# Macaron transformer block with pooling and forget-gate attention mixer, fp32

A Trainium2 kernel in Tile, and a series of changes to it. Each change is traced through the code, then its result is given.

Outside the attention core, activations stay transposed: channels lie on partitions and the 272 tokens (16 meta plus 256) run along the free axis, in sixteen slices `h[k]`. The code first collects `items`, weight steps made by `W` and other steps made by `C`, and `run` then emits them in order, with weight loads up to six steps ahead on `nc.sync` and weight splits up to two steps ahead. Each weight tile is split by ScalarE and VectorE into an F32R high part and a remainder, and `mm3` forms three TensorE products in PSUM, from which ScalarE and VectorE evacuate the sums. The first feed-forward, the mixer (pooling and forget-gate attention), the output projection and the second feed-forward follow one another and update `h` in place. Dependencies recorded from tile reads and writes order the engines, and a slot of a tag is reused once the earlier tile's last access is done.

## The reference

~~~python
import jax, jax.numpy as jnp
from jax import lax
import numpy as np
D_MODEL = 2048
BATCH = 1
SEQ = 256
DEPTH = 1
CHUNK = 64
N_META = 16
D_MIX = D_MODEL
D_POOL = D_MIX // 2
POOL_WINDOWS = (2, 4, 8, 16)
N_POOL_GROUPS = len(POOL_WINDOWS)
POOL_GROUP = D_POOL // N_POOL_GROUPS
D_ATT = D_MIX - D_POOL
HEAD_DIM = 128
N_HEADS = D_ATT // HEAD_DIM
D_IN = D_POOL + 3 * D_ATT + N_HEADS
D_FF = ((8 * D_MODEL // 3 + 255) // 256) * 256
Q_BLOCK = 128
EPS = 1e-6
kernel_name = "hymba_pool_fox_macaron_block"
def rmsnorm(x, g):
    xf = x.astype(jnp.float32)
    y = xf * lax.rsqrt(jnp.mean(xf * xf, axis=-1, keepdims=True) + EPS)
    return (y * g.astype(jnp.float32)).astype(x.dtype)
def swiglu(x, w_gate, w_up, w_down):
    return (jax.nn.silu(x @ w_gate) * (x @ w_up)) @ w_down
def pool_mixer(p, pool_w, pool_scale):
    B, L, _ = p.shape
    pg = p.reshape(B, L, N_POOL_GROUPS, POOL_GROUP)
    c = jnp.cumsum(pg.astype(jnp.float32), axis=1)
    c = jnp.pad(c, ((0, 0), (1, 0), (0, 0), (0, 0)))
    win = jnp.array(POOL_WINDOWS, dtype=jnp.int32)
    end = jnp.arange(1, L + 1, dtype=jnp.int32)[:, None]
    start = jnp.maximum(end - win[None, :], 0)
    gidx = jnp.arange(N_POOL_GROUPS, dtype=jnp.int32)[None, :]
    window_sum = c[:, end, gidx] - c[:, start, gidx]
    count = (end - start).astype(jnp.float32)[None, :, :, None]
    pooled = (window_sum / count - pg.astype(jnp.float32)).astype(p.dtype)
    mixed = jnp.einsum('blgc,gcd->blgd', pooled, pool_w)
    return mixed.reshape(B, L, D_POOL) * pool_scale
def fox_attention(q, k, v, log_f):
    B, L, H, Dh = q.shape
    scale = 1.0 / np.sqrt(Dh).astype(np.float32)
    cum = jnp.cumsum(log_f, axis=-1)
    n_blocks = -(-L // Q_BLOCK)
    Lp = n_blocks * Q_BLOCK
    qp = jnp.pad(q, ((0, 0), (0, Lp - L), (0, 0), (0, 0)))
    cqp = jnp.pad(cum, ((0, 0), (0, 0), (0, Lp - L)))
    qb = qp.reshape(B, n_blocks, Q_BLOCK, H, Dh).transpose(1, 0, 2, 3, 4)
    cqb = cqp.reshape(B, H, n_blocks, Q_BLOCK).transpose(2, 0, 1, 3)
    kpos = jnp.arange(L, dtype=jnp.int32)
    def one_block(args):
        qi, cqi, bi = args
        qpos = bi * Q_BLOCK + jnp.arange(Q_BLOCK, dtype=jnp.int32)
        s = jnp.einsum('bqhd,bkhd->bhqk', qi, k).astype(jnp.float32) * scale
        s = s + (cqi[:, :, :, None] - cum[:, :, None, :])
        s = jnp.where(qpos[:, None] >= kpos[None, :], s, -jnp.inf)
        pr = jax.nn.softmax(s, axis=-1)
        return jnp.einsum('bhqk,bkhd->bqhd', pr.astype(v.dtype), v)
    out = lax.map(one_block, (qb, cqb, jnp.arange(n_blocks, dtype=jnp.int32)))
    out = out.transpose(1, 0, 2, 3, 4).reshape(B, Lp, H * Dh)
    return out[:, :L]
def setup_inputs(seed: int = 0) -> dict:
    key = jax.random.key(seed)
    ks = jax.random.split(key, 20)
    f32 = jnp.float32
    def nrm(k, shape, s):
        return jax.random.normal(k, shape, f32) * s
    def gain(k, shape):
        return 1.0 + 0.05 * jax.random.normal(k, shape, f32)
    return {
        "x": jax.random.normal(ks[0], (BATCH, SEQ, D_MODEL), f32),
        "meta_tokens": nrm(ks[1], (N_META, D_MODEL), 1.0),
        "ffn1_norm": gain(ks[2], (DEPTH, D_MODEL)),
        "ffn1_w_gate": nrm(ks[3], (DEPTH, D_MODEL, D_FF), D_MODEL ** -0.5),
        "ffn1_w_up": nrm(ks[4], (DEPTH, D_MODEL, D_FF), D_MODEL ** -0.5),
        "ffn1_w_down": nrm(ks[5], (DEPTH, D_FF, D_MODEL), D_FF ** -0.5),
        "mix_norm": gain(ks[6], (DEPTH, D_MODEL)),
        "w_in": nrm(ks[7], (DEPTH, D_MODEL, D_IN), D_MODEL ** -0.5),
        "b_forget": jax.random.uniform(ks[8], (DEPTH, N_HEADS), f32, minval=1.0, maxval=5.0),
        "q_norm": gain(ks[9], (DEPTH, HEAD_DIM)),
        "k_norm": gain(ks[10], (DEPTH, HEAD_DIM)),
        "pool_w": nrm(ks[11], (DEPTH, N_POOL_GROUPS, POOL_GROUP, POOL_GROUP), POOL_GROUP ** -0.5),
        "pool_scale": 1.0 + 0.1 * jax.random.normal(ks[12], (DEPTH, D_POOL), f32),
        "w_out": nrm(ks[13], (DEPTH, D_MIX, D_MODEL), D_MIX ** -0.5),
        "ffn2_norm": gain(ks[14], (DEPTH, D_MODEL)),
        "ffn2_w_gate": nrm(ks[15], (DEPTH, D_MODEL, D_FF), D_MODEL ** -0.5),
        "ffn2_w_up": nrm(ks[16], (DEPTH, D_MODEL, D_FF), D_MODEL ** -0.5),
        "ffn2_w_down": nrm(ks[17], (DEPTH, D_FF, D_MODEL), D_FF ** -0.5),
    }
def reference(x, meta_tokens, ffn1_norm, ffn1_w_gate, ffn1_w_up, ffn1_w_down, mix_norm, w_in,
              b_forget, q_norm, k_norm, pool_w, pool_scale, w_out, ffn2_norm, ffn2_w_gate,
              ffn2_w_up, ffn2_w_down):
    B = x.shape[0]
    meta = jnp.broadcast_to(meta_tokens[None].astype(x.dtype), (B, N_META, D_MODEL))
    h = jnp.concatenate([meta, x], axis=1)
    L = h.shape[1]
    for i in range(DEPTH):
        h = h + 0.5 * swiglu(rmsnorm(h, ffn1_norm[i]), ffn1_w_gate[i], ffn1_w_up[i], ffn1_w_down[i])
        u = rmsnorm(h, mix_norm[i])
        z = u @ w_in[i]
        o = D_POOL
        p = z[..., :o]
        q = z[..., o:o + D_ATT].reshape(B, L, N_HEADS, HEAD_DIM)
        k = z[..., o + D_ATT:o + 2 * D_ATT].reshape(B, L, N_HEADS, HEAD_DIM)
        v = z[..., o + 2 * D_ATT:o + 3 * D_ATT].reshape(B, L, N_HEADS, HEAD_DIM)
        f_logit = z[..., o + 3 * D_ATT:]
        pool_out = pool_mixer(p, pool_w[i], pool_scale[i])
        q = rmsnorm(q, q_norm[i])
        k = rmsnorm(k, k_norm[i])
        log_f = jax.nn.log_sigmoid(f_logit.astype(jnp.float32) + b_forget[i].astype(jnp.float32))
        att_out = fox_attention(q, k, v, log_f.transpose(0, 2, 1))
        mix = jnp.concatenate([pool_out, att_out.astype(pool_out.dtype)], axis=-1)
        h = h + mix @ w_out[i]
        h = h + 0.5 * swiglu(rmsnorm(h, ffn2_norm[i]), ffn2_w_gate[i], ffn2_w_up[i], ffn2_w_down[i])
    return h[:, N_META:]
_drawn_inputs = setup_inputs
def setup_inputs(seed=0):
    import zlib
    import numpy as np
    out = dict(_drawn_inputs(seed))
    spreads = {}
    factors = {'q_norm': 6.121, 'k_norm': 6.045, 'ffn2_norm': 3.357}
    for name, (base, spread) in spreads.items():
        noise = np.random.default_rng([zlib.crc32(name.encode()), seed]).standard_normal(out[name].shape)
        drawn = base * np.exp(spread * noise) if base else spread * noise
        out[name] = __import__('jax').numpy.asarray(drawn.astype(out[name].dtype))
    for name, factor in factors.items():
        out[name] = (out[name] * factor).astype(out[name].dtype)
    return out
~~~

## The kernel

This version passes the check below.

~~~python
from contextlib import ExitStack
import concourse.bass as bass
import concourse.tile as tile
from concourse import mybir
from concourse._compat import with_exitstack
from concourse.masks import make_causal_mask, make_identity
F32 = mybir.dt.float32
F32R = mybir.dt.float32r
BF16 = mybir.dt.bfloat16
AF = mybir.ActivationFunctionType
ALU = mybir.AluOpType
P = 128
D = 2048
ND = D // P
FF = 5632
NF = FF // P
META = 16
SEQ = 256
L = META + SEQ
NH = 8
EPS = 1e-6
HALF = 8
THIRDS = ((0, 16), (16, 32), (32, 44))
WINDOWS = (2, 4, 8, 16)
G1, GM, G2, GQ, GK, PSC, BF = 0, 16, 32, 48, 49, 50, 58
NPAR = 64
@with_exitstack
def hymba_block(ctx: ExitStack, tc: tile.TileContext, t, out: bass.AP):
    nc = tc.nc
    const = ctx.enter_context(tc.tile_pool(name="const", bufs=1))
    rawp = ctx.enter_context(tc.tile_pool(name="rawp", bufs=7))
    hip = ctx.enter_context(tc.tile_pool(name="hip", bufs=4))
    lop = ctx.enter_context(tc.tile_pool(name="lop", bufs=4))
    actp = ctx.enter_context(tc.tile_pool(name="actp", bufs=1))
    tmp = ctx.enter_context(tc.tile_pool(name="tmp", bufs=2))
    tmp1 = ctx.enter_context(tc.tile_pool(name="tmp1", bufs=1))
    psa = ctx.enter_context(tc.tile_pool(name="psa", bufs=4, space=bass.MemoryType.PSUM))
    psb = ctx.enter_context(tc.tile_pool(name="psb", bufs=4, space=bass.MemoryType.PSUM))
    def ps_a(name):
        return psa.tile([P, 512], F32, tag="a", name=name)
    def ps_b(name):
        return psb.tile([P, 512], F32, tag="b", name=name)
    par = const.tile([P, NPAR], F32, tag="par", name="par")
    nc.scalar.dma_start(out=par, in_=t["par"])
    ones = const.tile([P, P], F32, tag="ones", name="ones")
    nc.vector.memset(ones, 1.0)
    ident = const.tile([P, P], F32, tag="ident", name="ident")
    make_identity(nc, ident)
    identb = const.tile([P, P], BF16, tag="identb", name="identb")
    make_identity(nc, identb)
    maskb = const.tile([P, P], BF16, tag="maskb", name="maskb")
    make_causal_mask(nc, maskb, mask_val=-1e30)
    nc.scalar.preload_act_table_set("natural_log_exp_and_others")
    h = []
    for q4 in range(4):
        hq = const.tile([P, 4, L], F32, tag=f"h{q4}", name=f"h{q4}")
        nc.scalar.dma_start(out=hq, in_=t["h0"][:, 4 * q4 : 4 * q4 + 4, :])
        h += [hq[:, i, :] for i in range(4)]
    def split(src, n, tag, scale=None, name=""):
        hi = actp.tile([P, L], F32R, tag=f"{tag}h", name=f"{name}h")
        lo = actp.tile([P, L], F32R, tag=f"{tag}l", name=f"{name}l")
        if scale is None:
            nc.scalar.copy(hi[:, :n], src)
            nc.vector.tensor_tensor(
                out=lo[:, :n], in0=src, in1=hi[:, :n].bitcast(F32), op=ALU.subtract
            )
        else:
            nc.scalar.activation(hi[:, :n], src, AF.Copy, scale=scale)
            nc.vector.scalar_tensor_tensor(
                out=lo[:, :n], in0=src, scalar=scale, in1=hi[:, :n].bitcast(F32),
                op0=ALU.mult, op1=ALU.subtract,
            )
        return hi[:, :n], lo[:, :n]
    class Norm:
        def __init__(self, name, off):
            self.name, self.off, self.n, self.acc = name, off, L - off, None
            self.R = tmp1.tile([P, L], F32, tag="R", name=f"R_{name}")[:, : self.n]
        def add(self, i):
            sq = tmp.tile([P, L], F32, tag="sq", name=f"sq_{self.name}{i}")[:, : self.n]
            if self.acc is None:
                self.acc = tmp1.tile([P, L], F32, tag="acc", name=f"acc_{self.name}")[:, : self.n]
                nc.scalar.activation(self.acc, h[i][:, self.off :], AF.Square)
            else:
                nc.scalar.activation(sq, h[i][:, self.off :], AF.Square)
                nc.vector.tensor_add(self.acc, self.acc, sq)
        def finish(self):
            ps = ps_b(f"ps_{self.name}")[:, : self.n]
            nc.tensor.matmul(ps, ones, self.acc, start=True, stop=True)
            v = tmp1.tile([P, L], F32, tag="nv", name=f"v_{self.name}")[:, : self.n]
            nc.vector.tensor_scalar(v, ps, 1.0 / D, EPS, op0=ALU.mult, op1=ALU.add)
            rsqrt(self.R, v, self.n, self.name)
    def rsqrt(out_, v, n, name):
        y = tmp1.tile([P, 2 * L], F32, tag="ry", name=f"ry_{name}")[:, :n]
        s = tmp1.tile([P, 2 * L], F32, tag="rs", name=f"rs_{name}")[:, :n]
        nc.scalar.activation(y, v, AF.Ln)
        nc.scalar.activation(y, y, AF.Exp, scale=-0.5)
        nc.vector.tensor_mul(s, y, y)
        nc.vector.scalar_tensor_tensor(out=s, in0=s, scalar=-0.5, in1=v, op0=ALU.mult, op1=ALU.mult)
        nc.vector.scalar_tensor_tensor(out=out_, in0=s, scalar=1.5, in1=y, op0=ALU.add, op1=ALU.mult)
    items = []
    def W(src, nk, fn):
        items.append(("w", src, nk, fn))
    def C(fn):
        items.append(("c", None, 0, fn))
    def mm3(ps, whl, x, k, first, last):
        wh, wl = whl[0][:, k, :], whl[1][:, k, :]
        nc.tensor.matmul(ps, wh, x[0], start=first, stop=False)
        nc.tensor.matmul(ps, wh, x[1], start=False, stop=False)
        nc.tensor.matmul(ps, wl, x[0], start=False, stop=last)
    def run(items):
        DMA_AHEAD, SPLIT_AHEAD = 6, 2
        ws = [i for i, it in enumerate(items) if it[0] == "w"]
        raws, splits = {}, {}
        st = {"d": 0, "s": 0}
        def do_dma():
            n = st["d"]
            _, src, nk, _ = items[ws[n]]
            raw = rawp.tile([P, HALF, P], F32, tag="raw", name=f"raw{n}")[:, :nk, :]
            nc.sync.dma_start(out=raw, in_=src)
            raws[n] = raw
            st["d"] += 1
        def do_split():
            n = st["s"]
            nk = items[ws[n]][2]
            raw = raws.pop(n)
            hi = hip.tile([P, HALF, P], F32R, tag="hi", name=f"hi{n}")[:, :nk, :]
            lo = lop.tile([P, HALF, P], F32R, tag="lo", name=f"lo{n}")[:, :nk, :]
            nc.scalar.copy(hi, raw)
            nc.vector.tensor_tensor(out=lo, in0=raw, in1=hi.bitcast(F32), op=ALU.subtract)
            splits[n] = (hi, lo)
            st["s"] += 1
        n = 0
        for kind, _, _, fn in items:
            if kind == "c":
                fn()
                continue
            while st["d"] < min(n + 1 + DMA_AHEAD, len(ws)):
                do_dma()
            while st["s"] < min(n + 1 + SPLIT_AHEAD, len(ws)):
                do_split()
            fn(splits.pop(n))
            n += 1
    def ffn(name, wgu, wd, x, norm, off, after):
        T = L - off
        g = {}
        def gate_up(j):
            units = ((0, 4), (4, 8), (8, 12), (12, 16)) if name == "f1" and j == 0 else ((0, 8), (8, 16))
            pss = {}
            def start():
                pss[0] = ps_a(f"{name}g{j}")[:, :T]
                pss[1] = ps_b(f"{name}u{j}")[:, :T]
            C(start)
            for lo_, hi_ in units:
                for w in range(2):
                    def mul(whl, w=w, lo_=lo_, hi_=hi_):
                        for k in range(lo_, hi_):
                            mm3(pss[w], whl, x[k], k - lo_, k == 0, k == ND - 1)
                    hf = lo_ // HALF
                    W(wgu[j, w, hf, :, lo_ - hf * HALF : hi_ - hf * HALF, :], hi_ - lo_, mul)
            def evac():
                a = tmp.tile([P, L], F32, tag="ea", name=f"{name}a{j}")[:, :T]
                b = tmp.tile([P, L], F32, tag="eb", name=f"{name}b{j}")[:, :T]
                nc.vector.tensor_mul(a, pss[0], norm.R)
                nc.scalar.activation(a, a, AF.Silu)
                nc.vector.tensor_mul(b, pss[1], norm.R)
                nc.vector.tensor_mul(b, b, a)
                g[j] = split(b, T, f"g{j % 16}", name=f"{name}s{j}")
            return evac
        def down(d, third):
            f0, f1 = THIRDS[third]
            pss = {}
            for s in range(f0, f1, HALF):
                nk = min(HALF, f1 - s)
                def mul(whl, s=s, nk=nk):
                    if s == f0:
                        pss[0] = ps_a(f"{name}d{third}_{d}")[:, :T]
                    for k in range(s, s + nk):
                        mm3(pss[0], whl, g[k], k - s, k == f0, k == f1 - 1)
                W(wd[s // HALF, d, :, :nk, :], nk, mul)
            def evac():
                nc.vector.scalar_tensor_tensor(
                    out=h[d][:, off:], in0=pss[0], scalar=0.5, in1=h[d][:, off:],
                    op0=ALU.mult, op1=ALU.add,
                )
                if third == len(THIRDS) - 1:
                    after(d)
            C(evac)
        for third, (f0, f1) in enumerate(THIRDS):
            for j in range(f0, f1):
                evac = gate_up(j)
                if j == 0:
                    C(norm.finish)
                C(evac)
            for d in range(ND):
                down(d, third)
    x1 = {}
    norm1 = Norm("n1", 0)
    def prep1(k):
        x1[k] = split(h[k], L, f"x{k}", scale=par[:, G1 + k : G1 + k + 1], name=f"x1_{k}")
    for k in range(ND):
        prep1(k)
    for k in range(ND):
        C(lambda k=k: norm1.add(k))
    x2 = {}
    nm = {}
    def after1(d):
        if d == 0:
            nm["mix"] = Norm("nm", 0)
        nm["mix"].add(d)
        x2[d] = split(h[d], L, f"x{d}", scale=par[:, GM + d : GM + d + 1], name=f"x2_{d}")
    ffn("f1", t["wgu1"], t["wd1"], x1, norm1, 0, after1)
    cu = {}
    heads = [dict() for _ in range(NH)]
    mix = {}
    def in_tile(j, evac):
        pss = {}
        for hf in range(2):
            def mul(whl, hf=hf):
                if hf == 0:
                    pss[0] = ps_a(f"z{j}")[:, :L]
                for k in range(HALF):
                    kk = hf * HALF + k
                    mm3(pss[0], whl, x2[kk], k, kk == 0, kk == ND - 1)
            W(t["win"][j, hf], HALF, mul)
        C(lambda: evac(pss[0]))
    def forget(ps):
        R = nm["mix"].R
        x, e, d, p = (tmp1.tile([NH, L], F32, tag=f"f_{n}", name=f"f_{n}") for n in "xedp")
        nc.vector.tensor_mul(x, ps[:NH, :], R[:NH, :])
        nc.vector.tensor_scalar_add(x, x, par[:NH, BF : BF + 1])
        nc.scalar.activation(e, x, AF.Abs)
        nc.scalar.activation(e, e, AF.Exp, scale=-1.0)
        nc.vector.tensor_scalar_add(d, e, 2.0)
        nc.vector.reciprocal(d, d)
        nc.vector.tensor_mul(e, e, d)
        nc.vector.tensor_mul(d, e, e)
        nc.vector.tensor_scalar_mul(p, d, 1.0 / 17)
        for c in (15, 13, 11, 9, 7, 5, 3):
            nc.vector.scalar_tensor_tensor(
                out=p, in0=p, scalar=1.0 / c, in1=d, op0=ALU.add, op1=ALU.mult
            )
        nc.vector.scalar_tensor_tensor(out=p, in0=p, scalar=1.0, in1=e, op0=ALU.add, op1=ALU.mult)
        nc.vector.tensor_scalar_min(x, x, 0.0)
        nc.vector.scalar_tensor_tensor(out=x, in0=p, scalar=-2.0, in1=x, op0=ALU.mult, op1=ALU.add)
        nc.vector.memset(p, 1.0)
        nc.vector.tensor_tensor_scan(
            out=d, data0=p, data1=x, initial=0.0, op0=ALU.mult, op1=ALU.add
        )
        nc.vector.tensor_scalar_mul(e, d, -1.0)
        cu["q"] = tmp1.tile([P, 2, L], F32, tag="cuq", name="cuq")
        cu["k"] = tmp1.tile([P, 2, L], F32, tag="cuk", name="cuk")
        nc.vector.memset(cu["q"], 1.0)
        nc.vector.memset(cu["k"], 1.0)
        for hd in range(NH):
            r, pl = 32 * (hd % 4), hd // 4
            nc.gpsimd.dma_start(out=cu["q"][r + 1 : r + 2, pl, :], in_=d[hd : hd + 1, :])
            nc.gpsimd.dma_start(out=cu["k"][r : r + 1, pl, :], in_=e[hd : hd + 1, :])
    def evac_kqv(hd, what):
        def f(ps):
            H = heads[hd]
            R = nm["mix"].R
            o = META if what == "q" else 0
            z = tmp.tile([P, L], F32, tag=f"z{what}", name=f"z{what}{hd}")[:, o:]
            nc.vector.tensor_mul(z, ps[:, o:], R[:, o:])
            H[what] = z
            if what != "v":
                if "sq" not in H:
                    H["sq"] = tmp.tile([P, L + SEQ], F32, tag="sqkq", name=f"sqkq{hd}", bufs=1)
                part = slice(0, L) if what == "k" else slice(L, L + SEQ)
                nc.scalar.activation(H["sq"][:, part], z, AF.Square)
        return f
    gqs = const.tile([P, 1], F32, tag="gqs", name="gqs")
    nc.vector.tensor_scalar_mul(gqs, par[:, GQ : GQ + 1], 1.0 / (P ** 0.5))
    def st_norm(hd):
        H = heads[hd]
        n = L + SEQ
        v = tmp1.tile([P, 2 * L], F32, tag="nvkq", name=f"nvkq{hd}")[:, :n]
        for part in (slice(0, L), slice(L, n)):
            m = part.stop - part.start
            ps = ps_b(f"nkq{hd}_{part.start}")[:, :m]
            nc.tensor.matmul(ps, ones, H["sq"][:, part], start=True, stop=True)
            nc.vector.tensor_scalar(v[:, part], ps, 1.0 / P, EPS, op0=ALU.mult, op1=ALU.add)
        r = tmp1.tile([P, 2 * L], F32, tag="rkq", name=f"rkq{hd}")[:, :n]
        rsqrt(r, v, n, f"kq{hd}")
        for what, part, g in (("k", slice(0, L), par[:, GK : GK + 1]), ("q", slice(L, n), gqs)):
            nc.vector.scalar_tensor_tensor(
                out=H[what], in0=H[what], scalar=g, in1=r[:, part], op0=ALU.mult, op1=ALU.mult
            )
    KB = ((0, META), (META, P + META), (P + META, L))
    def st_vt(hd):
        H = heads[hd]
        ps = ps_b(f"vt{hd}")
        vt = tmp.tile([P, 3, P], F32, tag="vt", name=f"vt{hd}")
        for b, (k0, k1) in enumerate(KB):
            if b == 0:
                nc.tensor.matmul(ps[:META, :P], H["v"][:, k0:k1], ident, start=True, stop=True)
            else:
                nc.tensor.transpose(ps[:, b * P : b * P + P], H["v"][:, k0:k1], ident)
        nc.scalar.copy(vt[:META, 0, :], ps[:META, :P])
        nc.scalar.copy(vt[:, 1:3, :], ps[:, P : 3 * P].rearrange("p (b d) -> p b d", d=P))
        H["vt"] = vt
    QB = ((0, P, P + META, 0), (P, 2 * P, L, P + META))
    SW = P + META + L
    def st_qk(hd):
        H = heads[hd]
        ps = ps_b(f"s{hd}")
        for q0, q1, nk, s0 in QB:
            o = ps[:, s0 : s0 + nk]
            nc.tensor.matmul(o, H["q"][:, q0:q1], H["k"][:, :nk], start=True, stop=False)
            r, pl = 32 * (hd % 4), hd // 4
            nc.tensor.matmul(
                o, cu["q"][r : r + 2, pl, META + q0 : META + q1], cu["k"][r : r + 2, pl, :nk],
                start=False, stop=False,
            )
            nc.tensor.matmul(o[:, nk - P :], identb, maskb, start=False, stop=True)
        pr = tmp.tile([P, SW], F32, tag="pr", name=f"pr{hd}")
        st = tmp.tile([P, 8], F32, tag="st", name=f"st{hd}")
        for b, (q0, q1, nk, s0) in enumerate(QB):
            o = ps[:, s0 : s0 + nk]
            mx, sm = st[:, b : b + 1], st[:, 2 + b : 3 + b]
            nc.vector.tensor_reduce(out=mx, in_=o, axis=mybir.AxisListType.X, op=ALU.max, negate=True)
            nc.scalar.activation(pr[:, s0 : s0 + nk], o, AF.Exp, bias=mx, accum_out=sm)
        nc.vector.reciprocal(st[:, 4:6], st[:, 2:4])
        for b, (q0, q1, nk, s0) in enumerate(QB):
            nc.vector.tensor_scalar_mul(
                pr[:, s0 : s0 + nk], pr[:, s0 : s0 + nk], st[:, 4 + b : 5 + b]
            )
        H["pr"] = pr
    def st_pt(hd):
        H = heads[hd]
        pr = H["pr"]
        ps1, ps0 = ps_b(f"pt1_{hd}"), ps_b(f"pt0_{hd}")
        a, b = QB[0][3], QB[1][3]
        nc.tensor.matmul(ps0[:META, 0:P], pr[:, a : a + META], ident, start=True, stop=True)
        nc.tensor.matmul(ps0[:META, P : 2 * P], pr[:, b : b + META], ident, start=True, stop=True)
        nc.tensor.transpose(ps1[:, 0:P], pr[:, a + META : a + META + P], ident)
        nc.tensor.transpose(ps1[:, P : 2 * P], pr[:, b + META : b + META + P], ident)
        nc.tensor.transpose(ps1[:, 2 * P : 3 * P], pr[:, b + META + P : b + L], ident)
        pt0 = tmp.tile([META, 2 * P], F32, tag="pt0", name=f"pt0s_{hd}")
        pt1 = tmp.tile([P, 3 * P], F32, tag="pt1", name=f"pt1s_{hd}")
        nc.scalar.copy(pt0, ps0[:META, : 2 * P])
        nc.vector.tensor_copy(pt1, ps1[:, : 3 * P])
        H["pt"] = (pt0, pt1)
    def st_pv(hd):
        H = heads[hd]
        pt0, pt1 = H["pt"]
        vt = H["vt"]
        ps = ps_b(f"o{hd}")[:, :SEQ]
        nc.tensor.matmul(ps, vt[:META, 0, :], pt0, start=True, stop=False)
        nc.tensor.matmul(ps, vt[:, 1, :], pt1[:, : 2 * P], start=False, stop=False)
        nc.tensor.matmul(ps[:, P:], vt[:, 2, :], pt1[:, 2 * P :], start=False, stop=True)
        mix[NH + hd] = split(ps, SEQ, f"g{NH + hd}", name=f"mix{NH + hd}")
    pooled = {}
    def evac_pool(c):
        def f(ps):
            R = nm["mix"].R
            p0 = tmp.tile([P, L], F32, tag="pz", name=f"pz{c}")
            nc.vector.tensor_mul(p0, ps, R)
            w = WINDOWS[c // 2]
            s, step = p0, 1
            while step < w:
                s2 = tmp.tile([P, L], F32, tag="pw", name=f"pw{c}_{step}")
                a = 2 * step - 1
                nc.vector.tensor_add(s2[:, a:], s[:, a:], s[:, a - step : L - step])
                s, step = s2, 2 * step
            m = tmp.tile([P, SEQ], F32, tag="pm", name=f"pm{c}")
            nc.vector.scalar_tensor_tensor(
                out=m, in0=s[:, META:], scalar=1.0 / w, in1=p0[:, META:], op0=ALU.mult, op1=ALU.subtract
            )
            pooled[c] = split(m, SEQ, f"pl{c % 4}", name=f"pl{c}")
        return f
    def pool_mix(half):
        def mul(whl):
            for gi in range(2):
                gr = 2 * half + gi
                for dt in range(2):
                    ps = ps_b(f"pmx{gr}_{dt}")[:, :SEQ]
                    for ct in range(2):
                        mm3(ps, whl, pooled[2 * gr + ct], gi * 4 + ct * 2 + dt, ct == 0, ct == 1)
                    d = 2 * gr + dt
                    mix[d] = split(ps, SEQ, f"g{d}", scale=par[:, PSC + d : PSC + d + 1], name=f"mix{d}")
        return mul
    at = {}
    def later(slot, fn, *a):
        at.setdefault(slot, []).append(lambda: fn(*a))
    for hd in range(NH):
        b = 3 * hd + 3
        later(b, st_norm, hd)
        later(b + 1, st_vt, hd)
        later(b + 2, st_qk, hd)
        later(b + 4, st_pt, hd)
        later(b + 5, st_pv, hd)
    slot = 0
    order = [(32, forget)]
    for hd in range(NH):
        order += [(16 + hd, evac_kqv(hd, "k")), (8 + hd, evac_kqv(hd, "q")), (24 + hd, evac_kqv(hd, "v"))]
    order += [(c, evac_pool(c)) for c in range(6)]
    tail = [(c, evac_pool(c)) for c in (6, 7)]
    for n, (j, ev) in enumerate(order):
        in_tile(j, (lambda ps, ev=ev, n=n: (nm["mix"].finish() if n == 0 else None, ev(ps))))
        for fn in at.get(n, ()):
            C(fn)
    W(t["pw"][0], HALF, pool_mix(0))
    for j, ev in tail:
        in_tile(j, ev)
    for s in sorted(at):
        if s >= len(order):
            for fn in at[s]:
                C(fn)
    x3 = {}
    wps = {}
    def out_half(d, hf):
        def mul(whl):
            if hf == 0:
                wps[d] = ps_a(f"wo{d}")[:, :SEQ]
            for k in range(HALF):
                src = mix[NH + k] if hf == 0 else mix[k]
                mm3(wps[d], whl, src, k, hf == 0 and k == 0, hf == 1 and k == HALF - 1)
        W(t["wout"][d, hf], HALF, mul)
    def out_evac(d):
        def f():
            nc.vector.tensor_add(h[d][:, META:], wps[d], h[d][:, META:])
            if d == 0:
                nm["f2"] = Norm("n2", META)
            nm["f2"].add(d)
            x3[d] = split(
                h[d][:, META:], SEQ, f"x{d}", scale=par[:, G2 + d : G2 + d + 1], name=f"x3_{d}"
            )
        C(f)
    out_half(0, 0)
    W(t["pw"][1], HALF, pool_mix(1))
    out_half(1, 0)
    out_half(0, 1)
    out_evac(0)
    out_half(1, 1)
    out_evac(1)
    for d in range(2, ND):
        out_half(d, 0)
        out_half(d, 1)
        out_evac(d)
    class Late:
        @property
        def R(self):
            return nm["f2"].R
        def finish(self):
            nm["f2"].finish()
    def after2(d):
        nc.scalar.dma_start(out=out[d], in_=h[d][:, META:])
    ffn("f2", t["wgu2"], t["wd2"], x3, Late(), META, after2)
    run(items)
def _tiles(w):
    k, n = w.shape
    return w.reshape(k // P // HALF, HALF, P, n // P, P).transpose(3, 0, 2, 1, 4)
def kernel(**inputs):
    import numpy as np
    import concourse.bacc as bacc
    from concourse.bass_utils import run_bass_kernel_spmd
    f = {k: np.asarray(v) for k, v in inputs.items()}
    arrays = {}
    h0 = np.concatenate([f["meta_tokens"], f["x"][0]], axis=0)
    arrays["h0"] = h0.T.reshape(ND, P, L).transpose(1, 0, 2)
    for i, n in ((1, "ffn1"), (2, "ffn2")):
        gu = [_tiles(f[f"{n}_w_{w}"][0]) for w in ("gate", "up")]
        arrays[f"wgu{i}"] = np.stack(gu, axis=1)
        wd = f[f"{n}_w_down"][0]
        wd = np.concatenate([wd, np.zeros((4 * P, D), wd.dtype)], axis=0)
        arrays[f"wd{i}"] = wd.reshape(6, HALF, P, ND, P).transpose(0, 3, 2, 1, 4)
    win = f["w_in"][0]
    win = np.concatenate([win, np.zeros((D, P - NH), win.dtype)], axis=1)
    arrays["win"] = _tiles(win)
    arrays["wout"] = _tiles(f["w_out"][0])[:, ::-1]
    pw = f["pool_w"][0].reshape(2, 2, 2, P, 2, P)
    arrays["pw"] = pw.transpose(0, 3, 1, 2, 4, 5).reshape(2, P, HALF, P)
    par = np.zeros((P, NPAR), np.float32)
    for c, n in ((G1, "ffn1_norm"), (GM, "mix_norm"), (G2, "ffn2_norm")):
        par[:, c : c + ND] = f[n][0].reshape(ND, P).T
    par[:, GQ] = f["q_norm"][0]
    par[:, GK] = f["k_norm"][0]
    par[:, PSC : PSC + 8] = f["pool_scale"][0].reshape(8, P).T
    par[:NH, BF] = f["b_forget"][0]
    arrays["par"] = par
    nc = bacc.Bacc("TRN2", target_bir_lowering=False, num_devices=1)
    ins, t = {}, {}
    for n, a in arrays.items():
        a = np.ascontiguousarray(a)
        ins[f"in_{n}"] = a
        t[n] = nc.dram_tensor(f"in_{n}", a.shape, F32, kind="ExternalInput").ap()
    out = nc.dram_tensor("out_0", (ND, P, SEQ), F32, kind="ExternalOutput").ap()
    with tile.TileContext(nc) as tc:
        hymba_block(tc, t, out)
    r = run_bass_kernel_spmd(nc, [ins], core_ids=[0])
    o = r.results[0]["out_0"]
    return np.ascontiguousarray(o.reshape(D, SEQ).T)[None]
~~~

## The check

Each version is built for the chip and then run in the instruction-level simulator with its race detector on. The run must end, and the outputs must be finite and agree with the reference within bounds. A version can fail by a data race (a PSUM bank conflict among them), a semaphore race, a deadlock, NaN or inf, wrong values, a read of memory that it has not written, or a refusal by the build. The simulator fills memory that was never written with NaN and refuses most reads of bytes that still belong to an earlier tile. Tile gives a tile its slot at its first write; tiles of one tag take their slots in the order in which the code first writes them, while other ready work may be reordered; a deadlock over slots is found when the kernel is built.

## Change 1, to the kernel above

~~~diff
--- before.py
+++ after.py
@@ -41,7 +41,13 @@
     def ps_b(name):
         return psb.tile([P, 512], F32, tag="b", name=name)
     par = const.tile([P, NPAR], F32, tag="par", name="par")
-    nc.scalar.dma_start(out=par, in_=t["par"])
+    nc.sync.dma_start(out=par, in_=t["par"])
+    zero = tmp.tile([P, L], F32, tag="ea", name="zero")
+    nc.vector.memset(zero, 0.0)
+    zero = zero.bitcast(BF16)
+    warm = ps_a("warm")
+    for _ in range(20):
+        nc.tensor.matmul(warm, zero[:, :P], zero[:, :512], start=True, stop=True)
     ones = const.tile([P, P], F32, tag="ones", name="ones")
     nc.vector.memset(ones, 1.0)
     ident = const.tile([P, P], F32, tag="ident", name="ident")
~~~

The change moves the `par` load to the `nc.sync` queue and adds a zeroed tile under tag `ea`, viewed as BF16, which feeds twenty matmuls into a PSUM tile `warm` that nothing reads. Two things are to be checked: whether the BF16 view `zero[:, :512]` lies wholly in bytes the memset wrote, and whether `zero` and `warm` give back their `ea` and `a` slots to later tiles.

`zero` is declared `[P, L]` in F32 with L = 272, so it has 1,088 bytes per partition, and `nc.vector.memset(zero, 0.0)` writes all of them. The bitcast names the same bytes as 544 two-byte columns. `zero[:, :512]` covers the first 1,024 bytes and `zero[:, :P]` the first 256. Both operands therefore lie in written bytes, and a zero F32 word is two zero BF16 values.

Tag `ea` has two slots of `[P, L]` F32, and `zero` takes the first without enlarging the tag. Its last reader is the twentieth matmul, which needs only the memset and the bank of `warm`. Tag `a` has four one-bank slots, and `warm` fills one with 512 F32 columns. Its last access is the same matmul, so the slot comes free although nothing reads it.

Later tiles in that bank begin with `start=True`, which, as the Trainium skill's page "PSUM — Partial Sum Buffer" states, overwrites instead of adding. The readers of `par` depend on its one DMA, whichever queue issues it.

Verdict: it passes the check.

Result: the version passed the check.

## Change 2, to the kernel above

~~~diff
--- before.py
+++ after.py
@@ -54,7 +54,10 @@
     h = []
     for q4 in range(4):
         hq = const.tile([P, 4, L], F32, tag=f"h{q4}", name=f"h{q4}")
-        nc.scalar.dma_start(out=hq, in_=t["h0"][:, 4 * q4 : 4 * q4 + 4, :])
+        for k0 in (0, 2):
+            nc.scalar.dma_start(
+                out=hq[:, k0 : k0 + 2, :], in_=t["h0"][:, 4 * q4 + k0 : 4 * q4 + k0 + 2, :]
+            )
         h += [hq[:, i, :] for i in range(4)]
     def split(src, n, tag, scale=None, name=""):
         hi = actp.tile([P, L], F32R, tag=f"{tag}h", name=f"{name}h")
@@ -144,14 +147,21 @@
         T = L - off
         g = {}
         def gate_up(j):
-            units = ((0, 4), (4, 8), (8, 12), (12, 16)) if name == "f1" and j == 0 else ((0, 8), (8, 16))
+            first = name == "f1" and j == 0
+            units = ((0, 2), (2, 4), (4, 8), (8, 12), (12, 16)) if first else ((0, 8), (8, 16))
             pss = {}
             def start():
                 pss[0] = ps_a(f"{name}g{j}")[:, :T]
                 pss[1] = ps_b(f"{name}u{j}")[:, :T]
             C(start)
             for lo_, hi_ in units:
+                if first:
+                    for k in range(lo_, hi_):
+                        C(lambda k=k: prep1(k))
                 for w in range(2):
+                    if name == "f1" and j == 1:
+                        for k in range(2 * lo_ // 2 + 4 * w, 2 * lo_ // 2 + 4 * w + 4):
+                            C(lambda k=k: norm.add(k))
                     def mul(whl, w=w, lo_=lo_, hi_=hi_):
                         for k in range(lo_, hi_):
                             mm3(pss[w], whl, x[k], k - lo_, k == 0, k == ND - 1)
@@ -185,11 +195,19 @@
                 if third == len(THIRDS) - 1:
                     after(d)
             C(evac)
+        held = None
+        held_j = 1 if name == "f1" else 0
         for third, (f0, f1) in enumerate(THIRDS):
             for j in range(f0, f1):
                 evac = gate_up(j)
-                if j == 0:
+                if j == 0 and name == "f1":
+                    held = evac
+                    continue
+                if j == held_j:
                     C(norm.finish)
+                if held is not None:
+                    C(held)
+                    held = None
                 C(evac)
             for d in range(ND):
                 down(d, third)
@@ -197,10 +215,6 @@
     norm1 = Norm("n1", 0)
     def prep1(k):
         x1[k] = split(h[k], L, f"x{k}", scale=par[:, G1 + k : G1 + k + 1], name=f"x1_{k}")
-    for k in range(ND):
-        prep1(k)
-    for k in range(ND):
-        C(lambda k=k: norm1.add(k))
     x2 = {}
     nm = {}
     def after1(d):
~~~

The change halves each `h0` load, moves `prep1` and `norm.add` into the item list around the first two gate/up tiles, and holds the first `evac` until after the second tile. Two things are to be checked: whether `norm1.acc` takes each `h[k]` exactly once before `norm.finish`, and whether each `x1[k]` is made before the matmuls that read it, with `pss` still held for the delayed `evac`.

For `j == 1` the units are (0, 8) and (8, 16). `range(2 * lo_ // 2 + 4 * w, 2 * lo_ // 2 + 4 * w + 4)` yields 0–3 and 4–7 for `lo_` 0, then 8–11 and 12–15 for `lo_` 8. That makes sixteen `norm.add(k)` items, and the old loop that queued them is deleted. `C(norm.finish)` is queued at `j == held_j`, after all of tile 1. The first `down` that rewrites `h` comes after tile 15. `acc` therefore holds each square once. For `f2`, `held_j` is 0, so its finish follows its own tile 0.

In tile 0 each of the five units queues `prep1(k)` for its own range ahead of its two weight items. The ranges cover 0–15, and `mul` looks up `x[k]` only when it runs. The eight two-slice loads of `h` stand before `run` in the code.

The held evacuation follows `norm.finish`, so `norm.R` is written. Until then f1g0 and f1g1 hold two of four `a` slots, and f1u0, f1u1 and the norm's `ps` hold three of four `b` slots. `C(start)` of tile 2 stands after both evacuations.

Verdict: it passes the check.

Result: the version passed the check.

## Change 3, on top of change 2

~~~diff
--- before.py
+++ after.py
@@ -41,7 +41,13 @@
     def ps_b(name):
         return psb.tile([P, 512], F32, tag="b", name=name)
     par = const.tile([P, NPAR], F32, tag="par", name="par")
-    nc.scalar.dma_start(out=par, in_=t["par"])
+    nc.sync.dma_start(out=par, in_=t["par"])
+    zero = tmp.tile([P, L], F32, tag="ea", name="zero")
+    nc.vector.memset(zero, 0.0)
+    zero = zero.bitcast(BF16)
+    warm = ps_a("warm")
+    for _ in range(20):
+        nc.tensor.matmul(warm, zero[:, :P], zero[:, :512], start=True, stop=True)
     ones = const.tile([P, P], F32, tag="ones", name="ones")
     nc.vector.memset(ones, 1.0)
     ident = const.tile([P, P], F32, tag="ident", name="ident")
@@ -51,14 +57,13 @@
     maskb = const.tile([P, P], BF16, tag="maskb", name="maskb")
     make_causal_mask(nc, maskb, mask_val=-1e30)
     nc.scalar.preload_act_table_set("natural_log_exp_and_others")
-    h = []
-    for q4 in range(4):
-        hq = const.tile([P, 4, L], F32, tag=f"h{q4}", name=f"h{q4}")
-        for k0 in (0, 2):
-            nc.scalar.dma_start(
-                out=hq[:, k0 : k0 + 2, :], in_=t["h0"][:, 4 * q4 + k0 : 4 * q4 + k0 + 2, :]
-            )
-        h += [hq[:, i, :] for i in range(4)]
+    hs = [const.tile([P, 4, L], F32, tag=f"h{q}", name=f"h{q}") for q in range(4)]
+    h = [hs[k // 4][:, k % 4, :] for k in range(ND)]
+    FIRST = ((0, 2), (2, 4), (4, 8), (8, 12), (12, 16))
+    def load_h(k0, k1):
+        nc.sync.dma_start(
+            out=hs[k0 // 4][:, k0 % 4 : k0 % 4 + k1 - k0, :], in_=t["h0"][:, k0:k1, :]
+        )
     def split(src, n, tag, scale=None, name=""):
         hi = actp.tile([P, L], F32R, tag=f"{tag}h", name=f"{name}h")
         lo = actp.tile([P, L], F32R, tag=f"{tag}l", name=f"{name}l")
@@ -118,6 +123,8 @@
         def do_dma():
             n = st["d"]
             _, src, nk, _ = items[ws[n]]
+            if n % 2 == 0 and n < 2 * len(FIRST):
+                load_h(*FIRST[n // 2])
             raw = rawp.tile([P, HALF, P], F32, tag="raw", name=f"raw{n}")[:, :nk, :]
             nc.sync.dma_start(out=raw, in_=src)
             raws[n] = raw
@@ -134,6 +141,8 @@
             st["s"] += 1
         n = 0
         for kind, _, _, fn in items:
+            while st["d"] < min(n + 1 + DMA_AHEAD, len(ws)):
+                do_dma()
             if kind == "c":
                 fn()
                 continue
@@ -148,7 +157,7 @@
         g = {}
         def gate_up(j):
             first = name == "f1" and j == 0
-            units = ((0, 2), (2, 4), (4, 8), (8, 12), (12, 16)) if first else ((0, 8), (8, 16))
+            units = FIRST if first else ((0, 8), (8, 16))
             pss = {}
             def start():
                 pss[0] = ps_a(f"{name}g{j}")[:, :T]
~~~

The change adds `warm` matmuls, moves the `par` and `h0` loads to `nc.sync`, issues `load_h` from inside `do_dma`, and runs the DMA loop before every item. Two things are to be checked: whether each `load_h` is issued before the `prep1` that reads its part of `hs`, and whether the earlier `raw` loads never need a slot whose releasing split comes later in the code.

`do_dma` calls `load_h(*FIRST[n // 2])` for loads 0, 2, 4, 6 and 8, so load 2u brings the range of unit u. Unit u's `prep1` items run when `run` has `n` = 2u, because each earlier unit holds two weight items. The loop at the top of every item has by then brought `st["d"]` to 2u + 7, past load 2u. Even the first item, `C(start)`, issues loads 0 to 6 before any `prep1`. Each reader of `hs` thus comes after its writer in the code and waits for that DMA's completion; the Trainium skill's page "DMA: Bandwidth & Descriptors" states that the completion semaphore, not the queue, shows that data has landed.

At counter `n` the newest load is n + 6, and with seven slots it reuses the slot of load n − 1. The previous weight item emitted splits up to n + 1, so split n − 1 already stands in the code. Five `raw` tiles are then outstanding, and seven at `n` = 0. Split 0, which load 7 waits for, needs nothing from a later `load_h`, so the `nc.sync` queue closes no circle.

Verdict: it passes the check.

Result: the version passed the check.

## Change 4, on top of change 3

~~~diff
--- before.py
+++ after.py
@@ -41,13 +41,7 @@
     def ps_b(name):
         return psb.tile([P, 512], F32, tag="b", name=name)
     par = const.tile([P, NPAR], F32, tag="par", name="par")
-    nc.sync.dma_start(out=par, in_=t["par"])
-    zero = tmp.tile([P, L], F32, tag="ea", name="zero")
-    nc.vector.memset(zero, 0.0)
-    zero = zero.bitcast(BF16)
-    warm = ps_a("warm")
-    for _ in range(20):
-        nc.tensor.matmul(warm, zero[:, :P], zero[:, :512], start=True, stop=True)
+    nc.scalar.dma_start(out=par, in_=t["par"])
     ones = const.tile([P, P], F32, tag="ones", name="ones")
     nc.vector.memset(ones, 1.0)
     ident = const.tile([P, P], F32, tag="ident", name="ident")
@@ -146,9 +140,7 @@
             if kind == "c":
                 fn()
                 continue
-            while st["d"] < min(n + 1 + DMA_AHEAD, len(ws)):
-                do_dma()
-            while st["s"] < min(n + 1 + SPLIT_AHEAD, len(ws)):
+            while st["s"] < min(n + 1 + (SPLIT_AHEAD if n > 8 else 1), len(ws)):
                 do_split()
             fn(splits.pop(n))
             n += 1
~~~

The change removes the `warm` matmuls, returns the `par` load to `nc.scalar`, drops the second DMA loop in `run`, and lowers the split lookahead to one for early weight items. Two things are to be checked: whether the remaining DMA loop fills `raws` before every `do_split` that pops it, and whether the seven `raw` slots suffice when fewer splits have been emitted.

The loop that remains, `while st["d"] < min(n + 1 + DMA_AHEAD, len(ws)):`, runs before every item, weight items included. When a weight item reaches the split loop, `st["d"]` is n + 7, so loads 0 to n + 6 are in `raws` or already popped. The split loop goes to n + 2 entries while `n` is at most 8 and to n + 3 afterwards, with the same cap `len(ws)`. Every `raws.pop(n)` therefore finds its load. `load_h` sits in `do_dma`, and unit u's `prep1` runs at `n` = 2u, when load 2u is long issued.

At counter `n` from 1 to 9, earlier items have emitted n + 1 splits, so the top loop leaves six `raw` tiles outstanding, and seven at `n` = 0. Load n + 6 takes the slot of load n − 1, whose split is already emitted. From `n` = 10 five are outstanding.

Nothing read `warm`, so its removal only frees an `a` slot and an `ea` slot earlier. `par` keeps one writer, which every reader waits for.

Verdict: it passes the check.

Result: the version passed the check.

## Change 5, to the kernel above

~~~diff
--- before.py
+++ after.py
@@ -225,36 +225,41 @@
         C(lambda: evac(pss[0]))
     def forget(ps):
         R = nm["mix"].R
-        x, e, d, p = (tmp1.tile([NH, L], F32, tag=f"f_{n}", name=f"f_{n}") for n in "xedp")
-        nc.vector.tensor_mul(x, ps[:NH, :], R[:NH, :])
-        nc.vector.tensor_scalar_add(x, x, par[:NH, BF : BF + 1])
-        nc.scalar.activation(e, x, AF.Abs)
-        nc.scalar.activation(e, e, AF.Exp, scale=-1.0)
-        nc.vector.tensor_scalar_add(d, e, 2.0)
-        nc.vector.reciprocal(d, d)
-        nc.vector.tensor_mul(e, e, d)
-        nc.vector.tensor_mul(d, e, e)
-        nc.vector.tensor_scalar_mul(p, d, 1.0 / 17)
+        v = {}
+        for nm_ in ("x", "e", "d", "t", "t2", "p", "cum", "neg"):
+            v[nm_] = tmp1.tile([NH, L], F32, tag=f"f_{nm_}", name=f"f_{nm_}")
+        onesf = tmp1.tile([NH, L], F32, tag="f_ones", name="f_ones")
+        nc.vector.memset(onesf, 1.0)
+        nc.vector.tensor_mul(v["x"], ps[:NH, :], R[:NH, :])
+        nc.vector.tensor_scalar_add(v["x"], v["x"], par[:NH, BF : BF + 1])
+        nc.scalar.activation(v["e"], v["x"], AF.Abs)
+        nc.scalar.activation(v["e"], v["e"], AF.Exp, scale=-1.0)
+        nc.vector.tensor_scalar_add(v["d"], v["e"], 2.0)
+        nc.vector.reciprocal(v["d"], v["d"])
+        nc.vector.tensor_mul(v["t"], v["e"], v["d"])
+        nc.vector.tensor_mul(v["t2"], v["t"], v["t"])
+        nc.vector.tensor_scalar_mul(v["p"], v["t2"], 1.0 / 17)
         for c in (15, 13, 11, 9, 7, 5, 3):
             nc.vector.scalar_tensor_tensor(
-                out=p, in0=p, scalar=1.0 / c, in1=d, op0=ALU.add, op1=ALU.mult
-            )
-        nc.vector.scalar_tensor_tensor(out=p, in0=p, scalar=1.0, in1=e, op0=ALU.add, op1=ALU.mult)
-        nc.vector.tensor_scalar_min(x, x, 0.0)
-        nc.vector.scalar_tensor_tensor(out=x, in0=p, scalar=-2.0, in1=x, op0=ALU.mult, op1=ALU.add)
-        nc.vector.memset(p, 1.0)
+                out=v["p"], in0=v["p"], scalar=1.0 / c, in1=v["t2"], op0=ALU.add, op1=ALU.mult
+            )
+        nc.vector.scalar_tensor_tensor(
+            out=v["p"], in0=v["p"], scalar=1.0, in1=v["t"], op0=ALU.add, op1=ALU.mult
+        )
+        nc.vector.tensor_scalar_min(v["x"], v["x"], 0.0)
+        nc.vector.scalar_tensor_tensor(
+            out=v["x"], in0=v["p"], scalar=-2.0, in1=v["x"], op0=ALU.mult, op1=ALU.add
+        )
         nc.vector.tensor_tensor_scan(
-            out=d, data0=p, data1=x, initial=0.0, op0=ALU.mult, op1=ALU.add
+            out=v["cum"], data0=onesf, data1=v["x"], initial=0.0, op0=ALU.mult, op1=ALU.add
         )
-        nc.vector.tensor_scalar_mul(e, d, -1.0)
-        cu["q"] = tmp1.tile([P, 2, L], F32, tag="cuq", name="cuq")
-        cu["k"] = tmp1.tile([P, 2, L], F32, tag="cuk", name="cuk")
+        nc.vector.tensor_scalar_mul(v["neg"], v["cum"], -1.0)
+        cu["q"] = tmp1.tile([2, NH, L], F32, tag="cuq", name="cuq")
+        cu["k"] = tmp1.tile([2, NH, L], F32, tag="cuk", name="cuk")
         nc.vector.memset(cu["q"], 1.0)
         nc.vector.memset(cu["k"], 1.0)
-        for hd in range(NH):
-            r, pl = 32 * (hd % 4), hd // 4
-            nc.gpsimd.dma_start(out=cu["q"][r + 1 : r + 2, pl, :], in_=d[hd : hd + 1, :])
-            nc.gpsimd.dma_start(out=cu["k"][r : r + 1, pl, :], in_=e[hd : hd + 1, :])
+        nc.gpsimd.dma_start(out=cu["q"][1:2], in_=v["cum"])
+        nc.gpsimd.dma_start(out=cu["k"][0:1], in_=v["neg"])
     def evac_kqv(hd, what):
         def f(ps):
             H = heads[hd]
@@ -307,10 +312,8 @@
         for q0, q1, nk, s0 in QB:
             o = ps[:, s0 : s0 + nk]
             nc.tensor.matmul(o, H["q"][:, q0:q1], H["k"][:, :nk], start=True, stop=False)
-            r, pl = 32 * (hd % 4), hd // 4
             nc.tensor.matmul(
-                o, cu["q"][r : r + 2, pl, META + q0 : META + q1], cu["k"][r : r + 2, pl, :nk],
-                start=False, stop=False,
+                o, cu["q"][:, hd, META + q0 : META + q1], cu["k"][:, hd, :nk], start=False, stop=False
             )
             nc.tensor.matmul(o[:, nk - P :], identb, maskb, start=False, stop=True)
         pr = tmp.tile([P, SW], F32, tag="pr", name=f"pr{hd}")
~~~

The change gives `forget` a separate tile for each intermediate and lays `cu["q"]` and `cu["k"]` out as two partitions by `NH` heads, each filled by one DMA. Two things are to be checked: whether the added `f_` tiles and the larger `cuq` and `cuk` fit in SBUF per partition beside the other pools, and whether each DMA puts head `hd`'s row where `st_qk` reads it.

`tmp1` has one slot per tag, and each tag costs its free bytes on every partition, however few partitions the tile names. R, `acc` and `nv` take 1,088 bytes each; `ry`, `rs`, `nvkq` and `rkq` take 2,176 each, together 11,968. The change makes nine `f_` tags of 1,088, which is 9,792. `[2, NH, L]` is 8 × 272 × 4 = 8,704 bytes, so `cuq` and `cuk` take 17,408. The pool needs 39,168 bytes.

The pools opened before it take 19,232 (`const`), 28,672 (`rawp`), 16,384 each (`hip`, `lop`), 78,336 (`actp`) and 33,152 (`tmp`), in all 192,160. The Trainium skill's page "SBUF — State Buffer" gives about 208 KiB usable, 212,992 bytes. Under 21,000 remain, little more than half of what `tmp1` asks for.

The rows agree: `v["cum"]` in order puts head `hd` at partition 1, row `hd` of `cu["q"]`, and `st_qk` reads `cu["q"][:, hd, ...]`. That does not help, because `tmp1` cannot be placed and the build stops at its allocation.

Verdict: the build refuses it.

Result: the version was refused by the build.

~~~text
ValueError: Not enough space for pool "tmp1" with 38.25 kb per partition, max_allocated=0 in MemoryType.SB. There was 20.1875 kb per partition left
  Pool allocated at kernel.py:36
  line 493, in kernel: hymba_block(tc, t, out)
~~~

## Change 6, on top of change 2

~~~diff
--- before.py
+++ after.py
@@ -139,7 +139,7 @@
                 continue
             while st["d"] < min(n + 1 + DMA_AHEAD, len(ws)):
                 do_dma()
-            while st["s"] < min(n + 1 + SPLIT_AHEAD, len(ws)):
+            while st["s"] < min(n + 1 + (SPLIT_AHEAD if n > 8 else 1), len(ws)):
                 do_split()
             fn(splits.pop(n))
             n += 1
@@ -215,6 +215,10 @@
     norm1 = Norm("n1", 0)
     def prep1(k):
         x1[k] = split(h[k], L, f"x{k}", scale=par[:, G1 + k : G1 + k + 1], name=f"x1_{k}")
+    for k in range(ND):
+        prep1(k)
+    for k in range(ND):
+        C(lambda k=k: norm1.add(k))
     x2 = {}
     nm = {}
     def after1(d):
~~~

The change lowers the early split lookahead to one and adds loops that call `prep1` for every `k` up front and queue `norm1.add` for every `k`, beside the calls already in `gate_up`. Two things are to be checked: whether the single-slot `x{k}` tiles can be written by each `prep1` call without a slot deadlock, and whether `norm1.acc` holds each channel's square exactly once at `norm.finish`.

The added loop calls `prep1(k)` directly, so sixteen pairs under tags `x{k}h` and `x{k}l` are emitted before `run`. The units of tile 0 call `prep1(k)` again, and the second call replaces `x1[k]` before any `mul` looks it up. The first pair is touched only by its own copy and subtraction, both earlier in the code. The second pair's first write waits for those alone, so the single slot passes on without a circle. Both pairs hold the same values. The shorter lookahead still leaves entry n in `splits`.

The second added loop queues `norm1.add(k)` for 0–15 ahead of all of `ffn("f1", ...)`. Inside, tile 1 still queues `norm.add(k)` for 0–3, 4–7, 8–11 and 12–15 on the same `norm1`. The first call sets `acc` to the square of `h[0]`, and the other thirty-one calls add to it. `C(norm.finish)` comes after all of them.

`acc` thus holds twice the sum of squares, and `1.0 / D` makes twice the mean. `norm.R` is too small by a factor of √2, and both `pss[0]` and `pss[1]` are scaled by it. The first feed-forward's term shrinks to about half in every token, and the output is wrong.

Verdict: it gives wrong values.

Result: the version gave wrong values.

~~~text
output 0 (1, 256, 2048): relative error 4.956e-01 (under 2e-2 is asked for); farthest at (0, 58, 1030): 12.456668853759766 for 0.6265642642974854
~~~

## Change 7, on top of change 3

~~~diff
--- before.py
+++ after.py
@@ -141,14 +141,12 @@
             st["s"] += 1
         n = 0
         for kind, _, _, fn in items:
-            while st["d"] < min(n + 1 + DMA_AHEAD, len(ws)):
-                do_dma()
             if kind == "c":
                 fn()
                 continue
             while st["d"] < min(n + 1 + DMA_AHEAD, len(ws)):
                 do_dma()
-            while st["s"] < min(n + 1 + SPLIT_AHEAD, len(ws)):
+            while st["s"] < min(n + 1 + (SPLIT_AHEAD if n > 8 else 1), len(ws)):
                 do_split()
             fn(splits.pop(n))
             n += 1
~~~

The change removes the DMA loop at the top of each item in `run`, keeps the one reached only by weight items, and lowers the early split lookahead to one. Two things are to be checked: whether the seven `raw` slots suffice under the shorter lookahead, and whether `load_h` has written each part of `hs` before the `prep1` item that reads it.

At weight item n the remaining DMA loop brings loads to n + 7, while n + 1 splits are already emitted for `n` from 1 to 9. Six `raw` tiles are then outstanding, seven at `n` = 0 and five from `n` = 10. Load n + 6 takes the slot of load n − 1, whose split is already emitted, so the seven slots suffice.

`load_h` is called only inside `do_dma`, and `do_dma` is now reached only by items of kind `"w"`. Tile 0 queues `C(start)`, then `prep1(0)` and `prep1(1)`, then its first weight item. `run` takes the three `"c"` items through `fn()` and `continue` while `st["d"]` is still 0. `prep1(0)` emits `nc.scalar.activation(hi[:, :n], src, AF.Copy, scale=scale)` on `h[0]`, a slice of `hs[0]`, tile `h0`.

Nothing earlier in the code writes that tile, so the read has no writer to wait for. `load_h(0, 2)` follows with load 0 and is ordered behind the reads. `prep1(0)` takes unwritten bytes of `h0`, on a chip as well. Units 1 to 4 are safe, because weight item 0 or 2 has issued their loads.

Verdict: it reads memory that it has not written, or goes out of bounds.

Result: the version read memory that it had not written, or went out of bounds.

~~~text
RuntimeError: Attempt to read data for sbuf tensor h0_125 (id: 12) accessed memory that's uninitialized
~~~

## Change 8, on top of change 3

~~~diff
--- before.py
+++ after.py
@@ -42,12 +42,6 @@
         return psb.tile([P, 512], F32, tag="b", name=name)
     par = const.tile([P, NPAR], F32, tag="par", name="par")
     nc.sync.dma_start(out=par, in_=t["par"])
-    zero = tmp.tile([P, L], F32, tag="ea", name="zero")
-    nc.vector.memset(zero, 0.0)
-    zero = zero.bitcast(BF16)
-    warm = ps_a("warm")
-    for _ in range(20):
-        nc.tensor.matmul(warm, zero[:, :P], zero[:, :512], start=True, stop=True)
     ones = const.tile([P, P], F32, tag="ones", name="ones")
     nc.vector.memset(ones, 1.0)
     ident = const.tile([P, P], F32, tag="ident", name="ident")
@@ -148,7 +142,7 @@
                 continue
             while st["d"] < min(n + 1 + DMA_AHEAD, len(ws)):
                 do_dma()
-            while st["s"] < min(n + 1 + SPLIT_AHEAD, len(ws)):
+            while st["s"] < min(n + 1 + (SPLIT_AHEAD if n > 8 else 1), len(ws)):
                 do_split()
             fn(splits.pop(n))
             n += 1
~~~

The change deletes `zero` and the `warm` matmuls, leaves `par` on `nc.sync`, keeps both DMA loops in `run`, and lowers the split lookahead to one while `n` is at most 8. Two things are to be checked: whether `load_h` for each `FIRST` range still precedes the `prep1` calls that read it, and whether `raw`, `hi` and `lo` slots are released in emission order under the shorter lookahead.

Load 2u carries `FIRST[u]`, because `do_dma` calls `load_h(*FIRST[n // 2])` when `n` is even and below 10. Unit u's `prep1` items are reached with 2u weight items done. The kept loop at the top of every item has then issued loads up to 2u + 6, so the range is already being loaded: at `C(start)` for units 0 to 3, and from `n` = 2 for unit 4, whose `prep1(12)` runs at `n` = 8. Every `prep1` has its writer earlier in the code.

The top loop issues load n + 6 into the slot of load n − 1. Item n − 1 or an earlier one has emitted split n − 1, so that `raw` slot's readers come first. Outstanding `raw` tiles number seven at `n` = 0, six up to `n` = 9 and five later.

For `n` up to 8 the newest split is n + 1, and it reuses the `hi` and `lo` slots of n − 3. Beyond that it is n + 2, reusing n − 2. The matmuls of those items were emitted earlier, so release follows code order. The second DMA loop finds its bound already met. `zero` and `warm` had no other readers.

Verdict: it passes the check.

Result: the version passed the check.
